# A change to a kernel

A Trainium2 kernel in Tile. Each change is traced through the code before it is run; then its result is given, and at the end why.

## The inputs

From the reference program:

~~~python
D_MODEL = 1024
BATCH = 1
SEQ = 1024
DEPTH = 2
FOX_HEADS = 8
FOX_HEAD_DIM = 64
FOX_WIDTH = FOX_HEADS * FOX_HEAD_DIM
RET_HEADS = 4
RET_HEAD_DIM = 128
RET_WIDTH = RET_HEADS * RET_HEAD_DIM
MIX_WIDTH = FOX_WIDTH + RET_WIDTH
IN_COLS = 3 * FOX_WIDTH + FOX_HEADS + 4 * RET_WIDTH
D_FF = 4 * D_MODEL
Q_BLOCK = 128
RET_CHUNK = 128
ROPE_BASE = 10000.0
LN_EPS = 1e-5
GN_EPS = 1e-5
DEEPNORM_ALPHA = (2 * DEPTH) ** 0.25
DEEPNORM_BETA = (8 * DEPTH) ** -0.25
kernel_name = "fox_retention_hybrid_deepnorm"
SPLITS = [FOX_WIDTH, 2 * FOX_WIDTH, 3 * FOX_WIDTH, 3 * FOX_WIDTH + FOX_HEADS,
          3 * FOX_WIDTH + FOX_HEADS + RET_WIDTH, 3 * FOX_WIDTH + FOX_HEADS + 2 * RET_WIDTH,
          3 * FOX_WIDTH + FOX_HEADS + 3 * RET_WIDTH]
_drawn_inputs = setup_inputs
def setup_inputs(seed: int = 0) -> dict:
    key = jax.random.key(seed)
    ks = jax.random.split(key, 12)
    f32 = jnp.float32
    x = jax.random.normal(ks[0], (BATCH, SEQ, D_MODEL), f32)
    w_in = jax.random.normal(ks[1], (DEPTH, D_MODEL, IN_COLS), f32) * D_MODEL ** -0.5
    col = jnp.arange(IN_COLS)
    is_value = (((col >= SPLITS[1]) & (col < SPLITS[2]))
                | ((col >= SPLITS[5]) & (col < SPLITS[6])))
    w_in = w_in * jnp.where(is_value, DEEPNORM_BETA, 1.0).astype(f32)
    w_out = jax.random.normal(ks[2], (DEPTH, MIX_WIDTH, D_MODEL), f32) * (MIX_WIDTH ** -0.5 * DEEPNORM_BETA)
    w_ff1 = jax.random.normal(ks[3], (DEPTH, D_MODEL, D_FF), f32) * (D_MODEL ** -0.5 * DEEPNORM_BETA)
    w_ff2 = jax.random.normal(ks[4], (DEPTH, D_FF, D_MODEL), f32) * (D_FF ** -0.5 * DEEPNORM_BETA)
    ln1_g = 1.0 + 0.02 * jax.random.normal(ks[5], (DEPTH, D_MODEL), f32)
    ln1_b = 0.02 * jax.random.normal(ks[6], (DEPTH, D_MODEL), f32)
    ln2_g = 1.0 + 0.02 * jax.random.normal(ks[7], (DEPTH, D_MODEL), f32)
    ln2_b = 0.02 * jax.random.normal(ks[8], (DEPTH, D_MODEL), f32)
    b_forget = jax.random.uniform(ks[9], (DEPTH, FOX_HEADS), f32, 1.0, 5.0)
    ret_gn_g = 1.0 + 0.02 * jax.random.normal(ks[10], (DEPTH, RET_HEADS, RET_HEAD_DIM), f32)
    return {"x": x, "w_in": w_in, "w_out": w_out, "w_ff1": w_ff1, "w_ff2": w_ff2,
            "ln1_g": ln1_g, "ln1_b": ln1_b, "ln2_g": ln2_g, "ln2_b": ln2_b,
            "b_forget": b_forget, "ret_gn_g": ret_gn_g}
def setup_inputs(seed=0):
    import zlib
    import numpy as np
    out = dict(_drawn_inputs(seed))
    spreads = {}
    factors = {'ret_gn_g': 8.0}
    for name, (base, spread) in spreads.items():
        noise = np.random.default_rng([zlib.crc32(name.encode()), seed]).standard_normal(out[name].shape)
        drawn = base * np.exp(spread * noise) if base else spread * noise
        out[name] = __import__('jax').numpy.asarray(drawn.astype(out[name].dtype))
    for name, factor in factors.items():
        out[name] = (out[name] * factor).astype(out[name].dtype)
    return out
~~~

## The kernel

This version passes the check below. Parts that the changes do not touch are left out, as marked.

~~~python
from contextlib import ExitStack
import numpy as np
import concourse.bass as bass
import concourse.tile as tile
from concourse import mybir
from concourse._compat import with_exitstack
F32 = mybir.dt.float32
F32R = mybir.dt.float32r
BF16 = mybir.dt.bfloat16
AF = mybir.ActivationFunctionType
ALU = mybir.AluOpType
PSUM = bass.MemoryType.PSUM
DRAM = bass.MemoryType.DRAM
P = 128
S = 1024
D = 1024
L = 2
FH, FD = 8, 64
RH, RD = 4, 128
NT = S // P
C_FQ, C_FK, C_FV = 0, 512, 1024
C_RQ, C_RK, C_RV, C_RG = 1544, 2056, 2568, 3080
ALPHA = (2 * L) ** 0.25
EPS = 1e-5
NEG = -1.0e30
BIG = 3.0e38
NM = 32
PRODUCTS = (1, 6, 2, 7, 5, 4, 3)
E_AHEAD = 4
E_STAGE = 4
E_RING = 6
E_GROUP = 4
E_EARLY = 4
LEAD = 6
TR_LAG = 2
LEAD_ORDER = (0, None, 1, None, 2, None, 3, None, 0, 1, 2, 3, 4, 5, 4, 5)
SPAN = 3.0
HALF_ROOM = 56
ACT_SLOTS = 11
RING = 4
AHEAD = 2
SC_BUFS = 4
PT_BUFS = 3
DEPTH = 2
LAG = 5
FILL = (18, 18, 18, 18, 18, 18, 4, 4)
QK_STEPS = 36
def _consts():
    half = RD // 2
    inv = np.float32(10000.0) ** (-np.arange(half, dtype=np.float32) / np.float32(half))
    ang = np.arange(S, dtype=np.float32)[:, None] * inv.astype(np.float32)[None, :]
    rope = np.stack([np.cos(ang), np.sin(ang)], axis=1).astype(np.float32)
    eye = np.eye(P, dtype=np.float32)
    j, i = np.meshgrid(np.arange(P), np.arange(P), indexing="ij")
    keep = (j <= i).astype(np.float32)
    neg = np.where(i <= j, 0.0, NEG).astype(np.float32)
    tok = np.arange(S, dtype=np.float64)
    gam = 1.0 - 2.0 ** (-5.0 - np.arange(RH, dtype=np.float64))
    gq = gam[None, :] ** (tok[:, None] - S / 2)
    gk = gam[None, :] ** (S / 2 - tok[:, None]) * RD**-0.5
    def cols(g):
        return g.astype(np.float32).reshape(NT, P, RH).transpose(1, 0, 2).reshape(P, NT * RH)
    cst = np.concatenate([eye, keep, keep, neg, cols(gq), cols(gk)], axis=1)
    return np.ascontiguousarray(cst), np.ascontiguousarray(rope)
@with_exitstack
def hybrid_trunk(ctx: ExitStack, tc, x, w_in, w_out, w_ff1, w_ff2, ln1_g, ln1_b, ln2_g, ln2_b,
                 b_forget, ret_gn_g, cst_d, rope_d, out):
    nc = tc.nc
    A, V, G, PE, SP = nc.scalar, nc.vector, nc.gpsimd, nc.tensor, nc.sync
    cp = ctx.enter_context(tc.tile_pool(name="cp", bufs=1))
    sp = ctx.enter_context(tc.tile_pool(name="sp", bufs=1))
    act = ctx.enter_context(tc.tile_pool(name="act", bufs=ACT_SLOTS))
    wp = ctx.enter_context(tc.tile_pool(name="wp", bufs=RING))
    dp = ctx.enter_context(tc.tile_pool(name="dp", bufs=1, space=DRAM))
    ps_mm = ctx.enter_context(tc.tile_pool(name="psmm", bufs=2, space=PSUM))
    ps_qk = ctx.enter_context(tc.tile_pool(name="psqk", bufs=2, space=PSUM))
    ps_tr = ctx.enter_context(tc.tile_pool(name="pstr", bufs=2, space=PSUM))
    ps_pv = ctx.enter_context(tc.tile_pool(name="pspv", bufs=2, space=PSUM))
    cst = cp.tile([P, 576], F32, tag="cst", name="cst")
    SP.dma_start(cst, cst_d)
    ident = cst[:, 0:128]
    keep2 = cst[:, 128:384]
    gq = cst[:, 512:544]
    gk = cst[:, 544:576]
    ibf = cp.tile([P, P], BF16, tag="ibf", name="ibf")
    V.tensor_copy(ibf, ident)
    mbf = cp.tile([P, P], BF16, tag="mbf", name="mbf")
    V.tensor_copy(mbf, cst[:, 384:512])
    half = cp.tile([P, HALF_ROOM], F32, tag="half", name="half")[:, 0:2]
    V.memset(half, -0.5)
    def small(shape, tag, bufs=2):
        return sp.tile(shape, F32, tag=tag, name=nm(tag), bufs=bufs)
    q_d = dp.tile([FH, 2, FD, S], F32R, tag="q_d", name="q_d")
    k_d = dp.tile([FH, 2, FD, S], F32R, tag="k_d", name="k_d")
    v_d = dp.tile([S, FH, 2, FD], F32R, tag="v_d", name="v_d")
    c_d = dp.tile([FH, S], F32, tag="c_d", name="c_d")
    r_d = dp.tile([S, RH * RD], F32, tag="r_d", name="r_d")
    x_d = dp.tile([S, D], F32, tag="x_d", name="x_d")
    x1_d = dp.tile([S, D], F32, tag="x1_d", name="x1_d")
    h_d = [dp.tile([P, 7, 512], F32, tag=f"h_d{j}", name=f"h_d{j}") for j in range(NM // 2)]
    t_d = [dp.tile([P, 4, 512], F32, tag=f"t_d{j}", name=f"t_d{j}") for j in range(NM // 2)]
    uid = [0]
    def nm(s):
        uid[0] += 1
        return f"{s}_{uid[0]}"
    rot = [0]
    def bank():
        rot[0] += 1
        if rot[0] % 2:
            return ps_mm.tile([P, 512], F32, tag="mm", name=nm("mm"))
        return ps_qk.tile([P, 512], F32, tag="qk", name=nm("qk"))
    def banks(n):
        pools = ((ps_tr, "tr"), (ps_pv, "pv")) if n % 2 == 0 else ((ps_mm, "mm"), (ps_qk, "qk"))
        return [q.tile([P, 512], F32, tag=t, name=nm(t)) for q, t in pools for _ in range(2)]
    waiting = []
    def defer(n, fn):
        waiting.append([n, fn])
    def tick():
        now = []
        for it in waiting:
            it[0] -= 1
            if it[0] <= 0:
                now.append(it)
        for it in now:
            waiting.remove(it)
        for it in now:
            it[1]()
    def settle():
        while waiting:
            tick()
    def split(hi, lo, src, scale=1.0):
        if scale == 1.0:
            A.copy(hi, src)
            V.tensor_tensor(lo, src, hi.bitcast(F32), op=ALU.subtract)
        else:
            A.mul(hi, src, scale)
            V.scalar_tensor_tensor(lo, src, scale, hi.bitcast(F32), op0=ALU.mult, op1=ALU.subtract)
    specs, order, ends = {}, [], []
    def spec(key, ap):
        specs[key] = ap
        order.append(key)
    for l in range(L):
        wi = w_in[l].rearrange("(k p) c -> p k c", p=P)
        wo = w_out[l].rearrange("(k p) c -> p k c", p=P)
        def block(name, c0, n):
            for g in range(2):
                spec((l, name, g), wi[:, 4 * g : 4 * g + 4, c0 : c0 + n])
        block("va", C_FV, 256)
        block("vb", C_FV + 256, 264)
        for r in range(2):
            for name, c0 in (("rq", C_RQ), ("rk", C_RK), ("rg", C_RG), ("rv", C_RV)):
                block((name, r), c0 + 256 * r, 256)
        for p in range(FH // 2):
            for name, c0 in (("fq", C_FQ), ("fk", C_FK)):
                spec((l, name, p), wi[:, :, c0 + 128 * p : c0 + 128 * p + 128])
        for ch in range(2):
            for c in (4, 6, 0, 2):
                spec((l, "wo", ch, c), wo[:, c : c + 2, 512 * ch : 512 * ch + 512])
        ends.append(len(order))
    place = {k: n for n, k in enumerate(order)}
    loaded, emitted, odd_home = {}, [0], [None]
    def load_next(after=None):
        key = order[emitted[0]]
        emitted[0] += 1
        src = specs[key]
        _, kk, cc = src.shape
        odd = key[1] == "vb"
        home, two = (odd_home[0], 1) if odd else (wp, 2)
        tags = ("vst", f"vhi{key[2]}", f"vlo{key[2]}") if odd else ("wst", "whi", "wlo")
        st = home.tile([P, kk, cc], F32, tag=tags[0], name=nm(tags[0]), bufs=two)
        if after is not None:
            V.tensor_copy(st[0:1, 0, 0:1], after)
        SP.dma_start(st, src)
        hi = home.tile([P, kk, cc], F32R, tag=tags[1], name=nm(tags[1]))
        lo = home.tile([P, kk, cc], F32R, tag=tags[2], name=nm(tags[2]))
        split(hi, lo, st)
        loaded[key] = (hi, lo)
    def weight(*key):
        while emitted[0] < min(ends[key[0]], place[key] + 1 + AHEAD):
            load_next()
        return loaded.pop(key)
    def mm3(ps, lhs, rhs, ks, first=True, last=True):
        n = len(ks)
        for i, k in enumerate(ks):
            for j, (a, b) in enumerate(((1, 0), (0, 1), (0, 0))):
                PE.matmul(ps, lhs(a, k), rhs(b, k), start=first and i == 0 and j == 0,
                          stop=last and i == n - 1 and j == 2)
    class Tokens:
        def __init__(self, pool, tag):
            self.t = {}
            self.pool, self.tag = pool, tag
        def tile(self, part, g, h):
            key = (part, g, h)
            if key not in self.t:
                self.t[key] = self.pool.tile([P, 4, 512], F32R, tag=self.tag, name=nm(self.tag))
            return self.t[key]
        def at(self, part, k, t0, n):
            t = self.t[(part, k // 4, t0 // 512)]
            return t[:, k % 4, t0 % 512 : t0 % 512 + n]
    def transpose_in(dst, src, tt, groups=2, banks_of=None):
        for g in range(groups):
            if banks_of is None:
                tr = ps_tr.tile([P, 4, P], F32, tag="tr", name=nm("tr"))
            else:
                tr = banks_of().rearrange("p (a b) -> p a b", b=P)
            for j in range(4):
                PE.transpose(tr[:, j, :], src[:, (4 * g + j) * P : (4 * g + j + 1) * P], ident)
            o = (tt % 4) * P
            split(dst.tile(0, g, tt // 4)[:, :, o : o + P], dst.tile(1, g, tt // 4)[:, :, o : o + P], tr)
    def transpose_half(srcs, scale, bias, dst):
        for kk in range(4):
            for k in (kk, kk + 4):
                tr = ps_tr.tile([P, 4, P], F32, tag="tr", name=nm("tr"))
                for i, src in enumerate(srcs):
                    PE.transpose(tr[:, i, :], src[:, k * P : (k + 1) * P], ident)
                A.activation(dst[k // 4][:, kk, :], tr.rearrange("p a b -> p (a b)"), AF.Identity,
                             bias=bias[:, k : k + 1], scale=scale[:, k : k + 1])
            yield kk
    def rstd_of(mv, n):
        sd = small([P, 2], "sd")[:, 0:n]
        G.tensor_scalar(sd, mv[:, :, 1], EPS, 1.0, op0=ALU.add, op1=ALU.mult)
        rs = small([P, 2], "rs")[:, 0:n]
        G.tensor_tensor(rs, sd, half[:, 0:n], op=ALU.pow)
        nb = small([P, 2], "nb")[:, 0:n]
        V.scalar_tensor_tensor(nb, mv[:, :, 0], -1.0, rs, op0=ALU.mult, op1=ALU.mult)
        return rs, nb
    def layernorm(z, st, g, b):
        mv = small([P, 1, 2], "mv")
        V.bn_aggr(mv[:, 0, :], st)
        V.scalar_tensor_tensor(z, z, mv[:, 0, 0:1], g, op0=ALU.subtract, op1=ALU.mult)
        sd = small([P, 2], "sd")[:, 0:1]
        G.tensor_scalar(sd, mv[:, :, 1], EPS, 1.0, op0=ALU.add, op1=ALU.mult)
        rs = small([P, 2], "rs")[:, 0:1]
        G.tensor_tensor(rs, sd, half[:, 0:1], op=ALU.pow)
        V.scalar_tensor_tensor(z, z, rs, b, op0=ALU.mult, op1=ALU.add)
    def layernorm_halves(z, st, g, b, dst):
# ... lines 237 to 248 left out
    def rows(ap, n):
        return ap.partition_broadcast(n)
    def project_values(l, xT, pool, prepare, z):
        wv = [weight(l, "va", g) for g in range(2)]
        def store(ps, t0, nt, h0):
            vt = pool.tile([P, nt, 4, 2, FD], F32R, tag="vt", name=nm("vt"), bufs=2)
            src = ps.rearrange("p (a b d) -> p a b d", b=2, d=FD)
            v4 = vt.rearrange("p t (a b) s d -> p (t a) (b s) d", b=2)
            split(v4[:, :, 0:4:3, :], v4[:, :, 1:3, :], src)
            dst = v_d[t0 * P : (t0 + nt) * P, h0 : h0 + 4, :, :]
            SP.dma_start(dst.rearrange("(t p) h s d -> p t (h s d)", p=P).bitcast(F32),
                         vt.rearrange("p t h s d -> p t (h s d)").bitcast(F32))
# ... lines 261 to 276 left out
    def forget_sums(z, pool):
        zf = z.rearrange("p t h -> p (t h)")
        n = NT * FH
        def t(name):
            return pool.tile([P, n], F32, tag=name, name=nm(name), bufs=1)
        na, e, u, d, ru, ln, sp = (t(s) for s in ("f_na", "f_e", "f_u", "f_d", "f_ru", "f_ln", "f_sp"))
# ... lines 283 to 290 left out
        V.scalar_tensor_tensor(sp, zf, 0.0, ln, op0=ALU.min, op1=ALU.subtract)
        ones = pool.tile([FH, 512], F32, tag="ones", name=nm("ones"), bufs=1)
        V.memset(ones, 1.0)
        sums = pool.tile([FH, S], F32, tag="f_c", name=nm("f_c"), bufs=1)
        def finish():
            for g in range(2):
                tr = ps_tr.tile([FH, 512], F32, tag="tr", name=nm("tr"))
                for j in range(4):
                    tt = 4 * g + j
                    PE.transpose(tr[:, j * P : (j + 1) * P], sp[:, tt * FH : (tt + 1) * FH], ident)
                V.tensor_tensor_scan(sums[:, 512 * g : 512 * g + 512], ones, tr,
                                     0.0 if g == 0 else sums[:, 511:512], op0=ALU.mult, op1=ALU.subtract)
            SP.dma_start(c_d, sums)
        defer(2, finish)
    def retention(l, r, xT, pool, cos, sin, gn, steps):
        def project(name):
            w = [weight(l, (name, r), g) for g in range(2)]
            for tp in range(NT // 2):
                ps = bank()
                for j in range(2):
                    mm3(ps[:, 256 * j : 256 * j + 256], lambda a, k: xT.at(a, k, (2 * tp + j) * P, P),
                        lambda b, k: w[k // 4][b][:, k % 4, :], range(8))
                yield tp, ps
                tick()
                steps[0] += 1
                if steps[0] % 2 == 0:
                    weight_sums(l, steps[0] // 2 - 1, ps)
        def rotate(name, gt, natural):
            trans = []
            def turn(nat):
                tr = ps_tr.tile([P, 2, 2, P], F32, tag="tr", name=nm("tr"))
                for h in range(2):
                    for j in range(2):
                        PE.transpose(tr[:, h, j, :], nat[:, j, h].rearrange("p a d -> p (a d)"), ident)
                tq = pool.tile([P, 2, 2, P], F32, tag="t" + name, name=nm("t" + name), bufs=4)
                A.copy(tq, tr)
                trans.append(tq)
            for tp, ps in project(name):
                p4 = ps.rearrange("p (t h a d) -> p t h a d", t=2, h=2, a=2)
                ra = pool.tile([P, 2, 2, 2, 64], F32, tag="ra", name=nm("ra"), bufs=2)
                rb = pool.tile([P, 2, 2, 2, 64], F32, tag="rb", name=nm("rb"), bufs=2)
# ... lines 332 to 339 left out
                nat = pool.tile([P, 2, 2, 2, 64], F32, tag="n" + name, name=nm("n" + name), bufs=4 if natural is not None else 2)
# ... lines 341 to 351 left out
        for tp, ps in project("rg"):
            gt = pool.tile([P, 2, 256], F32, tag="gt", name=nm("gt"), bufs=4)
# ... lines 354 to 358 left out
        def scores(tp, j, vt):
            tt = 2 * tp + j
            pa = ps_tr.tile([P, 512], F32, tag="tr", name=nm("tr"))
            for h in range(2):
                PE.matmul(pa[:, h * P : h * P + P], kT[tp][:, h, j, :], qT[tp][:, h, j, :], start=True, stop=True)
            if tt < NT - 1:
                for h in range(2):
                    PE.matmul(pa[:, 256 + h * P : 256 + h * P + P], kn[tp][:, j, h].rearrange("p a d -> p (a d)"),
                              vt[:, j, h, :], start=True, stop=True)
            inner = pool.tile([P, 256], F32, tag="inner", name=nm("inner"), bufs=2)
            V.tensor_tensor(inner, pa[:, 0:256], keep2, op=ALU.mult)
            if tt < NT - 1:
                states[tt + 1] = pool.tile([P, 256], F32, tag="state", name=nm("state"), bufs=3)
# ... lines 372 to 376 left out
        def outputs(tp, j, vt, inner):
            tt = 2 * tp + j
            po = ps_pv.tile([P, 512], F32, tag="pv", name=nm("pv"))
            for h in range(2):
                hs = slice(h * P, h * P + P)
                PE.matmul(po[:, hs], inner[:, hs], vt[:, j, h, :], start=True, stop=tt == 0)
                if tt > 0:
                    PE.matmul(po[:, hs], qT[tp][:, h, j, :], states[tt][:, hs], start=False, stop=True)
            st = small([P, 2, 6], "rst")
            mv = small([P, 2, 2], "rmv")
# ... lines 387 to 390 left out
            on = pool.tile([P, 256], F32, tag="on", name=nm("on"), bufs=2)
# ... lines 392 to 396 left out
        def core(tp, vt):
            inner = [scores(tp, j, vt) for j in range(2)]
            defer(1, lambda: [outputs(tp, j, vt, inner[j]) for j in range(2)])
        for tp, ps in project("rv"):
            vt = pool.tile([P, 2, 2, P], F32, tag="rvt", name=nm("rvt"), bufs=3)
            A.copy(vt.rearrange("p a b c -> p (a b c)"), ps)
            defer(2, lambda tp=tp, vt=vt: core(tp, vt))
    def project_qk(l, p, xT, pool=None):
        for name, dst, scale in (("fq", q_d, FD**-0.5), ("fk", k_d, 1.0)):
            w = weight(l, name, p)
            for hf in range(2):
                ps = ps_mm.tile([P, 512], F32, tag="mm", name=nm("mm"))
# ... lines 409 to 411 left out
                if pool is not None and hf == 1:
                    ev = pool.tile([P, 2, 512], F32R, tag="ev2", name=nm("ev"), bufs=1)
                else:
                    ev = wp.tile([P, 2, 512], F32R, tag="ev", name=nm("ev"), bufs=1)
# ... lines 416 to 421 left out
    def ret_transposes(mr, pool):
        for tt in range(NT):
            t = pool.tile([P, RH * RD], F32, tag="rl", name=nm("rl"), bufs=1)
            SP.dma_start(t, r_d[tt * P : tt * P + P, :])
            transpose_in(mr, t, tt, groups=1)
            yield
    def attention(pool, mixes, fill, need, take):
        pv, heads, sums, rels, pvq = {}, {}, {}, {}, []
        def load(h):
            qs = pool.tile([P, S], F32R, tag="qs", name=nm("qs"), bufs=2)
            SP.dma_start(qs.bitcast(F32), q_d[h].rearrange("s d n -> (s d) n").bitcast(F32))
            ks = []
            for part in range(2):
                kt = pool.tile([P, S], F32R, tag=f"ks{part}", name=nm("ks"), bufs=2)
                for a in range(2):
                    SP.dma_start(kt[64 * a : 64 * a + 64].bitcast(F32), k_d[h, part].bitcast(F32))
                ks.append(kt)
            vp = pool.tile([P, NT, P], F32R, tag="vp", name=nm("vp"), bufs=2)
            SP.dma_start(vp.bitcast(F32), v_d[:, h].rearrange("(t p) s d -> p t (s d)", p=P).bitcast(F32))
            heads[h] = (qs, ks, vp)
        def load_bias(h):
            ncb = pool.tile([P, S], F32, tag="ncb", name=nm("ncb"), bufs=1)
            SP.dma_start(ncb, rows(c_d[h], P))
            ref = small([P, 4], "ref")
            G.tensor_scalar(ref, ncb.rearrange("p (a b) -> p a b", b=256)[:, :, 0], -1.0, 1.0, op0=ALU.mult, op1=ALU.mult)
            sums[h] = (ncb, ref)
        def bias(h, qq):
            ncb, ref = sums[h]
            n = 256 * (qq + 1)
            rel = pool.tile([P, n], F32, tag=f"rel{qq}", name=nm("rel"), bufs=1)
            G.tensor_scalar(rel[:, 0:n], ncb[:, 0:n], ref[:, qq : qq + 1], 1.0, op0=ALU.add, op1=ALU.mult)
            rels[(h, qq)] = rel
        def front(h, qq, probs):
            qs, ks, _ = heads[h]
            n = 256 * (qq + 1)
            rel = rels.pop((h, qq))
            for rb in (2 * qq, 2 * qq + 1):
                ne = (rb + 1) * P
                sc = pool.tile([P, n], F32, tag=f"sc{qq}", name=nm("sc"), bufs=2)
                mx = None
                nw = max(ne, 256)
                cw = 512 if nw <= 512 or nw % 256 == 0 else nw // 2
                for c0 in range(0, nw, cw):
                    w = min(cw, nw - c0)
                    we = min(w, ne - c0)
                    ps = ps_qk.tile([P, 512], F32, tag="qk", name=nm("qk"))
                    last = c0 + w == nw
                    for part in range(2):
                        PE.matmul(ps[:, 0:w], qs[:, rb * P : rb * P + P], ks[part][:, c0 : c0 + w],
                                  start=part == 0, stop=part == 1 and not last)
                    if last:
                        o = rb * P - c0
                        PE.matmul(ps[:, o : o + P], ibf, mbf, start=False, stop=True)
                    m2 = small([P, 1], "mx", 6)
                    V.tensor_tensor_reduce(out=sc[:, c0 : c0 + we], in0=ps[:, 0:we], in1=rel[:, c0 : c0 + we], scale=-1.0,
                                           scalar=BIG if mx is None else mx, op0=ALU.add, op1=ALU.min, accum_out=m2)
                    mx = m2
                    if not last:
                        yield
                sm = small([P, 1], "sm", 4)
                A.activation(sc[:, 0:ne], sc[:, 0:ne], AF.Exp, bias=mx, scale=-1.0, accum_out=sm)
                ri = small([P, 1], "ri", 4)
                V.reciprocal(ri, sm)
                G.tensor_scalar(sc[:, 0:ne], sc[:, 0:ne], ri, 1.0, op0=ALU.mult, op1=ALU.mult)
                probs.append(sc)
                yield
        def back(h, qq, probs):
            for jp in range(qq + 1):
                diag = jp == qq
                tr = ps_tr.tile([P, 4, P], F32, tag="tr", name=nm("tr"))
                js = (2 * jp + 1, 2 * jp) if diag else (2 * jp, 2 * jp + 1)
                for i, j in enumerate(js):
                    for rb in range(2):
                        if diag and i == 0 and rb == 0:
                            continue
                        PE.transpose(tr[:, 2 * i + rb, :], probs[rb][:, j * P : j * P + P], ident)
                pt = [pool.tile([P, 4, P], F32R, tag=f"pt{a}", name=nm("pt"), bufs=PT_BUFS) for a in range(2)]
                f = 1 if diag else 0
                if diag:
                    for a in range(2):
                        G.memset(pt[a][:, 0, :].bitcast(F32), 0.0)
                split(pt[0][:, f:4, :], pt[1][:, f:4, :], tr[:, f:4, :])
                pvq.append((h, qq, jp, js, pt))
                yield
                if len(pvq) > LAG:
                    values(*pvq.pop(0))
                    yield
        def values(h, qq, jp, js, pt):
            p, e = h // 2, h % 2
            diag = jp == qq
            hq = qq // 2
            if (h, hq) not in pv:
                pv[(h, hq)] = ps_pv.tile([P, 512], F32, tag="pv", name=nm("pv"))
            ob = pv[(h, hq)]
            vp = heads[h][2]
            for i, j in enumerate(js):
                for b in range(2):
                    PE.matmul(ob[:, (qq % 2) * 256 : (qq % 2) * 256 + 256], vp[:, j, :], pt[b][:, 2 * i : 2 * i + 2, :],
                              start=qq % 2 == 0 and jp == 0 and i == 0 and b == 0,
                              stop=qq % 2 == 1 and diag and i == 1 and b == 1)
            if qq % 2 == 1 and diag:
                if p not in mixes:
                    mixes[p] = act.tile([P, 2, S], F32R, tag="act", name=nm("mix"))
                m = mixes[p]
                own = slice(64 * e, 64 * e + 64)
                oth = slice(64 - 64 * e, 128 - 64 * e)
                hs = slice(512 * hq, 512 * hq + 512)
                ot = pool.tile([P, 512], F32, tag="ot", name=nm("ot"), bufs=1)
                A.copy(ot[own], ob[oth])
                V.tensor_tensor(ot[own], ot[own], ob[own], op=ALU.add)
                split(m[own, 0, hs], m[own, 1, hs], ot[own])
        steps = [(h, qq) for h in range(FH) for qq in range(4)]
        def merge(gens):
            counts = [n for n, _ in gens]
            done = [0] * len(gens)
            live = [n > 0 for n in counts]
            while any(live):
                i = min((i for i in range(len(gens)) if live[i]), key=lambda i: (done[i] + 0.5) / counts[i] * (SPAN if i == 1 else 1.0))
                done[i] += 1
                if next(gens[i][1], gens) is gens:
                    live[i] = False
        def fronts(st, probs):
            h, qq = st
            return (2 * (1 + qq // 2), front(h, qq, probs))
        probs = {st: [] for st in steps}
        load(0)
        load_bias(0)
        for j in range(DEPTH + 1):
            bias(*steps[j])
        for j in range(DEPTH):
            merge([fronts(steps[j], probs[steps[j]])])
        for i, st in enumerate(steps):
            h, qq = st
            n = fill(h, qq)
            if h + 1 < FH:
                if qq == 0:
                    if h % 2 == 1:
                        need((h + 1) // 2)
                    load(h + 1)
                if qq == 3 - DEPTH:
                    load_bias(h + 1)
            gens = [(2 * (qq + 1), back(h, qq, probs[st]))]
            if i + DEPTH < len(steps):
                nx = steps[i + DEPTH]
                gens.append(fronts(nx, probs[nx]))
            if n:
                gens.append((n, take(n)))
            merge(gens)
            if i + DEPTH + 1 < len(steps):
                bias(*steps[i + DEPTH + 1])
        while pvq:
            values(*pvq.pop(0))
    def layer(l, xT, nxt):
        src = x if l == 0 else x_d
        with tc.tile_pool(name=f"p1_{l}", bufs=1, reuse_waits="tile") as pool:
            cos = pool.tile([P, NT, 64], F32, tag="cos", name=nm("cos"))
            sin = pool.tile([P, NT, 64], F32, tag="sin", name=nm("sin"))
            rp = rope_d.rearrange("(t p) s d -> p t s d", p=P)
            gn = pool.tile([P, RH * RD], F32, tag="gn", name=nm("gn"))
            staged = {}
            def fetch(tp):
                xs = act.tile([P, 2, D], F32, tag="act", name=nm("xs"))
                for j in range(2):
                    SP.dma_start(xs[:, j, :], x[(2 * tp + j) * P : (2 * tp + j + 1) * P, :])
                staged[tp] = xs
            def prepare(tp):
                if l == 0 and tp < NT // 2:
                    for j in range(2):
                        transpose_in(xT, staged[tp][:, j, :], 2 * tp + j)
            if l == 0:
                fetch(0)
                load_next()
                load_next()
                for tp in range(1, NT // 2):
                    fetch(tp)
                prepare(0)
            SP.dma_start(cos, rp[:, :, 0, :])
            SP.dma_start(sin, rp[:, :, 1, :])
            SP.dma_start(gn, rows(ret_gn_g[l].rearrange("h d -> (h d)"), P))
            z = pool.tile([P, NT, FH], F32, tag="z", name=nm("z"), bufs=1)
            with tc.tile_pool(name=f"p1v_{l}", bufs=1, reuse_waits="tile") as odd_home[0]:
                project_values(l, xT, pool, prepare, z)
            with tc.tile_pool(name=f"p1r_{l}", bufs=1, reuse_waits="tile") as part:
                forget_sums(z, part)
                steps = [0]
                for r in range(2):
                    retention(l, r, xT, part, cos, sin, gn, steps)
                for _ in project_qk(l, 0, xT):
                    pass
                settle()
        mix = {}
        mr = Tokens(act, "act")
        with tc.tile_pool(name=f"p2_{l}", bufs=1, reuse_waits="tile") as pool:
            def rest():
                for p in range(1, FH // 2):
                    yield from project_qk(l, p, xT, pool)
                yield from ret_transposes(mr, pool)
            work = rest()
            done = [0, 0.0]
            def fill(h, qq):
                done[1] += FILL[h] * (qq + 1) / 10
                return max(0, int(done[1]) - done[0])
            def take(n):
                for _ in range(n):
                    done[0] += 1
                    next(work, None)
                    yield
            def need(p):
                while done[0] < QK_STEPS * p:
                    done[0] += 1
                    next(work, None)
            attention(pool, mix, fill, need, take)
            for _ in work:
                pass
        def mixed(part, c, t0, n):
            if c < 4:
                return mix[c][:, part, t0 : t0 + n]
            return mr.at(part, c - 4, t0, n)
        right = {}
        def wide(name):
            return act.tile([P, 4, 512], F32R, tag="act", name=nm(name))
        with tc.tile_pool(name=f"p3_{l}", bufs=1, reuse_waits="tile") as outer:
            for p in (1, 2):
                right[p] = [outer.tile([P, 4, 512], F32R, tag=f"x{p}{part}", name=nm("xop")) for part in range(2)]
            raw = {}
            with tc.tile_pool(name=f"p3a_{l}", bufs=1, reuse_waits="tile") as pool:
                acc = []
                for tt in range(NT):
                    if tt < 6:
                        a = pool.tile([P, D], F32, tag=f"acc{tt}", name=nm("acc"))
                    else:
                        if tt == 6:
                            pair = act.tile([P, 2, D], F32, tag="act", name=nm("acc"))
                        a = pair[:, tt - 6, :]
                    SP.dma_start(a, src[tt * P : (tt + 1) * P, :])
                    acc.append(a)
                gT = small([P, 8], "gT", 1)
                bT = small([P, 8], "bT", 1)
                SP.dma_start(gT, ln1_g[l].rearrange("(k p) -> p k", p=P))
                SP.dma_start(bT, ln1_b[l].rearrange("(k p) -> p k", p=P))
                stats = small([P, NT, 2, 6], "stats", 1)
                def turn(hf):
                    for g in range(2):
                        raw[(g, hf)] = act.tile([P, 4, 512], F32, tag="act", name=nm("xraw"))
                    return transpose_half([acc[4 * hf + i] for i in range(4)], gT, bT, [raw[(g, hf)] for g in range(2)])
                def first_half():
                    for kk in turn(0):
                        if kk % 2 == 1:
                            c2 = slice(kk - 1, kk + 1)
                            for g, p in enumerate((1, 2)):
                                split(right[p][0][:, c2], right[p][1][:, c2], raw[(g, 0)][:, c2])
                def done(tt, ch, ps):
                    zz = acc[tt][:, 512 * ch : 512 * ch + 512]
                    V.scalar_tensor_tensor(zz, zz, ALPHA, ps, op0=ALU.mult, op1=ALU.add)
                    V.bn_stats(stats[:, tt, ch, :], zz)
                def norm(tt):
                    mv = small([P, 1, 2], "mv")
                    V.bn_aggr(mv[:, 0, :], stats[:, tt])
                    rs, nb = rstd_of(mv, 1)
                    A.activation(acc[tt], acc[tt], AF.Identity, bias=nb, scale=rs)
                    A.dma_start(x1_d[tt * P : (tt + 1) * P, :], acc[tt])
                    if tt == 3:
                        defer(2, first_half)
                ps = banks(1) + banks(0)
                order_c = (4, 6, 0, 2)
                for c in order_c:
                    w = weight(l, "wo", 0, c)
                    for tt in range(NT):
                        mm3(ps[tt], lambda a, k: mixed(a, k, tt * P, P), lambda b, k: w[b][:, k - c, :], (c, c + 1),
                            c == order_c[0], c == order_c[-1])
                        if c == order_c[-1]:
                            done(tt, 0, ps[tt])
                w = {c: weight(l, "wo", 1, c) for c in order_c}
                for tt in range(NT):
                    ps = bank()
                    for c in order_c:
                        mm3(ps, lambda a, k: mixed(a, k, tt * P, P), lambda b, k: w[c][b][:, k - c, :], (c, c + 1),
                            c == order_c[0], c == order_c[-1])
                    done(tt, 1, ps)
                    norm(tt)
                    tick()
                settle()
                begin, main = feed_forward_in(l, raw, right, outer)
                begin(turn(1))
            with tc.tile_pool(name=f"p4_{l}", bufs=1, reuse_waits="tile") as pool:
                operands = Operands(l)
                main(pool, operands)
        with tc.tile_pool(name=f"p5_{l}", bufs=1, reuse_waits="tile") as operands.pool:
            feed_forward_out(l, operands, nxt)
    def feed_forward_in(l, raw, right, outer):
        w1 = w_ff1[l].rearrange("(k p) c -> p k c", p=P)
        NJ = NM // 2
        def wide(name):
            return act.tile([P, 4, 512], F32R, tag="act", name=nm(name))
        def low(n):
            return (wp.tile([P, 4 * n, P], F32R, tag="whi", name=nm("whi")),
                    wp.tile([P, 4 * n, P], F32R, tag="wlo", name=nm("wlo")))
        def lead_weights(j):
            st = wp.tile([P, 8, P], F32, tag="wst", name=nm("wst"), bufs=2)
            SP.dma_start(st, w1[:, :, 256 * j : 256 * j + P])
            hi, lo = low(2)
            split(hi, lo, st)
            return {1: (hi[:, 0:4], lo[:, 0:4]), 2: (hi[:, 4:8], lo[:, 4:8])}
        def pair_weights(j, ops):
            st = []
            for g in range(2):
                t = wp.tile([P, 4, 256], F32, tag="wst", name=nm("wst"), bufs=2)
                SP.dma_start(t, w1[:, 4 * g : 4 * g + 4, 256 * j : 256 * j + 256])
                st.append(t)
            a11, a21, a12, a22 = (t[:, :, P * m : P * m + P] for t in st for m in range(2))
            if 1 not in ops:
                hi, lo = low(2)
                for g, a in enumerate((a11, a12)):
                    split(hi[:, 4 * g : 4 * g + 4], lo[:, 4 * g : 4 * g + 4], a)
                    ops[g + 1] = (hi[:, 4 * g : 4 * g + 4], lo[:, 4 * g : 4 * g + 4])
            s = act.tile([P, 4, 4, P], F32, tag="act", name=nm("ws"))
            V.tensor_tensor(s[:, 2], a21, a22, op=ALU.add)
            V.tensor_tensor(s[:, 0], s[:, 2], a11, op=ALU.subtract)
            V.tensor_tensor(s[:, 1], a11, a21, op=ALU.subtract)
            V.tensor_tensor(s[:, 3], a12, s[:, 0], op=ALU.subtract)
            for g, names in enumerate(((6, 7), (5, 3))):
                hi, lo = low(2)
                split(hi, lo, s[:, 2 * g : 2 * g + 2].rearrange("p a b c -> p (a b) c"))
                for i, n in enumerate(names):
                    ops[n] = (hi[:, 4 * i : 4 * i + 4], lo[:, 4 * i : 4 * i + 4])
            hi, lo = low(1)
            split(hi, lo, a22)
            ops[4] = (hi, lo)
            return ops
        def product(p, ps, ops, first, last):
            for k in range(4):
                for n, (a, b) in enumerate(((1, 0), (0, 1), (0, 0))):
                    PE.matmul(ps, ops[p][a][:, k, :], right[p][b][:, k, :], start=first and k == 0 and n == 0,
                              stop=last and k == 3 and n == 2, skip_group_check=True)
        def square(dst):
            A.activation(dst, dst, AF.Relu)
            A.activation(dst, dst, AF.Square)
        def piece(tag, bufs):
            return (outer if tag in ("c11", "s1") else pools[0]).tile([P, 512], F32, tag=tag, name=nm(tag), bufs=bufs)
        def corner(ps):
            c11 = piece("c11", LEAD)
            A.activation(c11, ps, AF.Relu)
            A.activation(c11, c11, AF.Square)
            return c11
        def lead(j):
            ops = lead_weights(j)
            yield
            ps = bank()
            product(1, ps, ops, True, True)
            s1 = piece("s1", LEAD)
            A.copy(s1, ps)
            yield
            product(2, ps, ops, False, True)
            begun[j] = (s1, corner(ps))
            yield
        def sums(half):
            c = slice(2 * half, 2 * half + 2)
            b11, b12, b21, b22 = (raw[k][:, c] for k in ((0, 0), (0, 1), (1, 0), (1, 1)))
            V.tensor_tensor(b11, b12, b11, op=ALU.subtract)
            V.tensor_tensor(b12, b22, b12, op=ALU.subtract)
            def part(p, src):
                split(right[p][0][:, c], right[p][1][:, c], src)
            part(3, b22)
            part(7, b12)
            part(5, b11)
            V.tensor_tensor(b11, b22, b11, op=ALU.subtract)
            part(6, b11)
            V.tensor_tensor(b21, b21, b11, op=ALU.subtract)
            part(4, b21)
        begun, ready, pools = {}, {}, []
        def begin(turning):
            leads = [lead(j) for j in range(LEAD)]
            next(leads[0])
            next(leads[1])
            with tc.manual_schedule(engines={mybir.EngineType.PE}):
                for n, what in enumerate(LEAD_ORDER):
                    if n + 2 < LEAD:
                        next(leads[n + 2])
                    if what is None:
                        kk = next(turning)
                        if kk == 1:
                            for p in (3, 7, 5, 6, 4):
                                right[p] = [wide("xop") for _ in range(2)]
                            sums(0)
                        if kk == 3:
                            sums(1)
                    else:
                        next(leads[what])
            ready[0] = pair_weights(0, {1: None, 2: None})
        def main(j, pool, operands):
            ops = ready.pop(j)
            if j + 1 < NJ:
                ready[j + 1] = pair_weights(j + 1, {1: None, 2: None} if j + 1 < LEAD else {})
            rest = pool.tile([P, 3, 512], F32, tag="rest", name=nm("rest"), bufs=2)
            c12, c22, c21 = (rest[:, i, :] for i in range(3))
            ps = banks(j)
            if j in begun:
                s1, c11 = begun.pop(j)
            else:
                product(1, ps[0], ops, True, True)
                s1 = piece("s1", LEAD)
                A.copy(s1, ps[0])
# ... lines 824 to 843 left out
            t = pool.tile([P, 4, 512], F32, tag="hs", name=nm("hs"))
# ... lines 845 to 851 left out
        def rest_of(pool, operands):
            pools.append(pool)
            for j in range(NJ):
                main(j, pool, operands)
        return begin, rest_of
    def weight_sums(l, j, after):
        w2 = w_ff2[l].rearrange("(j m p) d -> j p m d", m=2, p=P)
        wr = act.tile([P, 2, D], F32, tag="act", name=nm("wr"))
        V.tensor_copy(wr[0:1, 0, 0:1], after[0:1, 0:1])
        SP.dma_start(wr, w2[j])
        t = act.tile([P, 4, 512], F32, tag="act", name=nm("ts"))
        b11, b12, b21, b22 = (wr[:, m, 512 * h : 512 * h + 512] for m in range(2) for h in range(2))
        V.tensor_tensor(t[:, 0, :], b12, b11, op=ALU.subtract)
        V.tensor_tensor(t[:, 2, :], b22, b12, op=ALU.subtract)
        V.tensor_tensor(t[:, 1, :], b22, t[:, 0, :], op=ALU.subtract)
        V.tensor_tensor(t[:, 3, :], b21, t[:, 1, :], op=ALU.subtract)
        SP.dma_start(t_d[j], t)
    class Operands:
        def __init__(self, l):
            w2 = w_ff2[l].rearrange("(j m p) (h d) -> j p m h d", m=2, p=P, h=2)
            self.left = {1: 0, 2: 1, 4: 2, 5: 3, 6: 4, 7: 5, 3: 6}
            self.right = {1: lambda j: w2[j][:, 0, 0], 2: lambda j: w2[j][:, 1, 0], 3: lambda j: w2[j][:, 1, 1],
                          4: lambda j: t_d[j][:, 3], 5: lambda j: t_d[j][:, 0], 6: lambda j: t_d[j][:, 1],
                          7: lambda j: t_d[j][:, 2]}
            self.todo = [(p, j) for p in PRODUCTS for j in range(NM // 2)]
            self.ready, self.sent, self.pool = {}, 0, None
        def ahead(self, n):
            while self.sent < min(len(self.todo), n):
                p, j = self.todo[self.sent]
                early = self.sent < 2 * E_EARLY
                if early and self.sent % 4 < 2:
                    st = wp.tile([P, 2, 512], F32, tag="wst", name=nm("est"), bufs=2)
                elif early:
                    if self.sent % 2 == 0:
                        self.two = act.tile([P, 4, 512], F32, tag="act", name=nm("est"))
                    st = self.two[:, 2 * (self.sent % 2) : 2 * (self.sent % 2) + 2, :]
                else:
                    st = self.pool.tile([P, 2, 512], F32, tag="est", name=nm("est"), bufs=E_STAGE)
                SP.dma_start(st[:, 0, :], h_d[j][:, self.left[p], :])
                SP.dma_start(st[:, 1, :], self.right[p](j))
                if self.sent < E_EARLY:
                    both = act.tile([P, 4, 512], F32R, tag="act", name=nm("eboth"))
                    hi, lo = both[:, 0:2, :], both[:, 2:4, :]
                elif early:
                    hi = wp.tile([P, 2, 512], F32R, tag="whi", name=nm("ehi"))
                    lo = wp.tile([P, 2, 512], F32R, tag="wlo", name=nm("elo"))
                else:
                    hi = self.pool.tile([P, 2, 512], F32R, tag="ehi", name=nm("ehi"), bufs=E_RING)
                    lo = self.pool.tile([P, 2, 512], F32R, tag="elo", name=nm("elo"), bufs=E_RING)
                split(hi, lo, st)
                self.ready[(p, j)] = (hi, lo)
                self.sent += 1
        def take(self, p, j):
            self.ahead(self.todo.index((p, j)) + 1 + E_AHEAD)
            return self.ready.pop((p, j))
    def feed_forward_out(l, operands, nxt):
        NJ = NM // 2
        keep = operands.pool
        def affine(gd, bd, after):
            g = keep.tile([P, D], F32, tag="lg", name=nm("lg"))
            b = keep.tile([P, D], F32, tag="lb", name=nm("lb"))
            for t in (g, b):
                V.tensor_copy(t[0:1, 0:1], after)
            SP.dma_start(g, rows(gd[l], P))
            SP.dma_start(b, rows(bd[l], P))
            return g, b
# ... lines 918 to 920 left out
        def residual(tp, after):
# ... lines 922 to 924 left out
            if tp == 2:
                a = keep.tile([P, 2, D], F32, tag="acc", name=nm("acc"))
            else:
                a = act.tile([P, 2, D], F32, tag="act", name=nm("acc"))
# ... lines 929 to 939 left out
        def triple(ps, i, ops, first, last):
            for n, (x_, y) in enumerate(((1, 0), (0, 1), (0, 0))):
                PE.matmul(ps, ops[x_][:, 0, i * P : i * P + P], ops[y][:, 1, :], start=first and n == 0,
                          stop=last and n == 2, skip_group_check=True)
        def product(p, ps, first, last, done):
            group = E_GROUP if p == PRODUCTS[-1] else 1
            for j0 in range(0, NJ, group):
                ops = [operands.take(p, j) for j in range(j0, j0 + group)]
                for j in range(j0, j0 + group):
                    if (p, j) in hooks:
# ... lines 950 to 957 left out
        def z(half, i, dh):
            tt = i if half == 2 else i + 4
            return acc[tt // 2][:, tt % 2, 512 * dh : 512 * dh + 512], tt
        def big(name):
            return act.tile([P, 4, 512], F32, tag="act", name=nm(name))
        def scaled_plus(zz, other):
            V.scalar_tensor_tensor(zz, zz, ALPHA, other, op0=ALU.mult, op1=ALU.add)
# ... lines 965 to 993 left out
        def add(half, dh, ps):
            def go(i):
                zz, _ = z(half, i, dh)
                V.tensor_tensor(zz, zz, ps[i], op=ALU.add)
                if dh == (0 if half == 2 else 1):
                    tt = z(half, i, dh)[1]
                    if half == 2:
                        defer(1 + 2 * i, lambda: finish(tt))
                    else:
                        finish(tt)
            return go
# ... lines 1005 to 1014 left out
_INS = ['x', 'w_in', 'w_out', 'w_ff1', 'w_ff2', 'ln1_g', 'ln1_b', 'ln2_g', 'ln2_b', 'b_forget', 'ret_gn_g']
def kernel(**inputs):
# ... lines 1017 to 1020 left out
    def put(name, a):
        arrays[name] = a
        args.append(nc.dram_tensor(name, a.shape, mybir.dt.from_np(a.dtype), kind="ExternalInput").ap())
# ... lines 1024 to 1029 left out
    args.append(nc.dram_tensor("out_0_dram", (S, D), F32, kind="ExternalOutput").ap())
    with tile.TileContext(nc, schedule_with_timeline_sim=True) as tc:
        hybrid_trunk(tc, *args)
    r = _run(nc, [arrays], core_ids=[0])
    return r.results[0]["out_0_dram"].reshape(1, S, D)
~~~

## The check

Each version is built for the chip and then run in the instruction-level simulator with its race detector on. The run must end, and the outputs must be finite and agree with the reference within bounds. A version can fail by a data race, a semaphore race, a deadlock, NaN or inf, wrong values, a read of memory that it has not written, or a refusal by the build. The simulator fills memory that was never written with NaN and refuses most reads of bytes that still belong to an earlier tile. Tile gives a tile its slot at its first write; tiles of one tag take their slots in the order in which the code first writes them, while other ready work may be reordered; a deadlock over slots is found when the kernel is built.

## Change 1, to the kernel above

~~~diff
--- before.py
+++ after.py
@@ -43,7 +43,7 @@
 PT_BUFS = 3
 DEPTH = 2
 LAG = 5
-FILL = (18, 18, 18, 18, 18, 18, 4, 4)
+FILL = (36, 18, 18, 18, 18, 3, 3, 3)
 QK_STEPS = 36
 def _consts():
     half = RD // 2
@@ -630,7 +630,8 @@
                 while done[0] < QK_STEPS * p:
                     done[0] += 1
                     next(work, None)
-            attention(pool, mix, fill, need, take)
+            with tc.manual_schedule(engines={mybir.EngineType.PE}):
+                attention(pool, mix, fill, need, take)
             for _ in work:
                 pass
         def mixed(part, c, t0, n):
~~~

### Trace

1. The diff, in order.
 - Hunk 1: `FILL` goes from `(18, 18, 18, 18, 18, 18, 4, 4)` to `(36, 18, 18, 18, 18, 3, 3, 3)`. It sets how many steps of `work` are taken per head. Those steps issue `project_qk` (tag `mm`, `ev`, `ev2`) and `ret_transposes` (tag `tr`, `rl`, `act`).
 - Hunk 2: `attention(...)` is wrapped in `tc.manual_schedule(engines={mybir.EngineType.PE})`. It touches every TensorE instruction in attention, hence PSUM tags `qk` (2), `tr` (2), `pv` (2), `mm` (2), and the tiles those matmuls release, among them `pt0`, `pt1`, `sc*`, `qs`, `ks*`, `vp`.

2. `FILL`: does `load(h+1)` still follow its projections? `need((h + 1) // 2)` runs at h = 1, 3, 5 and loops `while done[0] < QK_STEPS * p`. Head 0 adds 36·(1+2+3+4)/10 = 36, so `done[0]` is about 36 before h = 1. By h = 3 the total is 72, and by h = 5 it is 108. Any rounding shortfall is made up by `need` itself, so the count cannot fall behind.

3. `FILL` sum: 36+72+9 = 117 against 116 before. If three pairs take 36 steps each, with eight transposes after, work is 116 steps. A surplus call is `next(work, None)`, which is harmless, and `for _ in work` drains any remainder. `project_qk` is partly left out, so its step count is not verified here, but neither line depends on it for completion.

4. `manual_schedule` on TensorE. The same construct encloses the `LEAD_ORDER` loop in `begin`, where the code spells out a matmul and transpose sequence by hand. Read that way, it keeps TensorE instructions in the order the code issues them, while other engines may still be reordered. Question: is attention's issue order free of slot cycles?

5. `front` first. `sc{qq}` has 2 buffers, and `front(h, qq)` allocates two. `front(1, 0)` is issued in step i = 2; `back(0, 0)` read the earlier `sc0` tiles in step i = 0. The readers precede the new writers in code order. For `qk`, each bank is read by `V.tensor_tensor_reduce` right after its matmuls, with no later TensorE instruction needed. No cycle there.

6. `back` next. Each jp allocates one `tr` bank (2 slots) and one `pt0`/`pt1` pair (`PT_BUFS = 3`). The split moves `tr` into `pt`, and then `pvq.append(...)`. The reader of `pt` is `values`, called in `back` only under `if len(pvq) > LAG` with `LAG = 5`. So the first `values` is issued after the sixth append.

7. Running it by hand, numbering entries: step (0,0) gives entry 0; step (0,1) gives 1, 2; step (0,2) gives 3, 4, 5. After entry 5, `len(pvq)` is 6 and `values` of entry 0 is issued. Issue order on TensorE is therefore transposes 0, 1, 2, 3, 4, 5, then values 0, with fronts and projections interleaved.

8. Slots for `pt`: entries 0, 1, 2 take all three. Entry 3's first write (the `G.memset` if diagonal, else the split) must wait until entry 0's `pt` is released, and its last readers are the matmuls of values 0.

9. Slots for `tr`: 0→A, 1→B, 2→A, 3→B, 4→A, 5→B. Transposes 5 need B back from entry 3, which frees it once split 3 has read it. Split 3 writes `pt` of entry 3, which waits for values 0. Values 0 stand after transposes 5 in the fixed TensorE order. The ring closes: transposes 5 → split 3 → values 0 → transposes 5.

10. Could something break the ring? `ret_transposes` uses `tr` only late in `work`, and an extra `tr` user would only tighten it. `A.copy` and the subtract in `split` both write `pt`, so neither can read all of `tr` without the slot. No other call of `values` precedes; `while pvq` is after the loop. Before the change, TensorE could issue values 0 as soon as split 0 was done, ahead of transposes 3 to 5, which is how `LAG` 5 lived with three buffers.

11. Memory order and operands are otherwise unchanged: no new name, shape or operand appears, so no race or unwritten read arises from these hunks.

12. Weighing: the `FILL` change is benign. The fixed TensorE order makes a slot cycle in the third step of head 0, on any schedule, because six `pt` entries must be outstanding with three slots and two `tr` banks. Such a slot deadlock should be found at the build. The one assumption is that `manual_schedule` holds code order. Forecast: deadlock.

Verdict before the run: it deadlocks (chance of passing: 5 in 100).

### Result

The version deadlocked.

~~~text
DeadlockException: Deadlock detected!
Tile gT_3384_17960 (needed by I-17962, InstDMACopy from kernel.py::661) is waiting for a slot of tag 'gT' of pool 'sp' (bufs=1); all of that tag's slots are held by gT_1280_6405.
Tile bT_3385_17961 (needed by I-17963, InstDMACopy from kernel.py::662) is waiting for a slot of tag 'bT' of pool 'sp' (bufs=1); all of that tag's slots are held by bT_1281_6406.
Tile vp_605_4098 (needed by I-4099, InstDMACopy from kernel.py::440) is waiting for a slot of tag 'vp' of pool 'p2_0' (bufs=2); all of that tag's slots are held by vp_470_3638, vp_499_3706.
Tile rl_1074_5715 (needed by I-5716, InstDMACopy from kernel.py::425) is waiting for a slot of tag 'rl' of pool 'p2_0' (bufs=1); all of that tag's slots are held by rl_1051_5641.
Tile whi_613_4118 (needed by I-4120, InstTensorCopy from kernel.py::133) is waiting for a slot of tag 'whi' of pool 'wp' (bufs=4); all of that tag's slots are held by whi_421_3391, whi_461_3559, whi_501_3710, whi_564_3926.
Tile wst_811_4817 (needed by I-4818, InstDMACopy from kernel.py::173) is waiting for a slot of tag 'wst' of pool 'wp' (bufs=2); all of that tag's slots are held by wst_612_4116, wst_711_4466.
Tile pt_548_3861 (needed by I-3863, InstTensorCopy from kernel.py::133) is waiting for a slot of tag 'pt0' of pool 'p2_0' (bufs=3); all of that tag's slots are held by pt_505_3722, pt_525_3782, pt_528_3796.
Tile ncb_727_4510 (needed by I-4511, InstDMACopy from kernel.py::444) is waiting for a slot of tag 'ncb' of pool 'p2_0' (bufs=1); all of that tag's slots are held by ncb_628_4160.
Tile tr_553_3886 (needed by I-3887, InstMatmult from kernel.py::497) is waiting for a slot of tag 'tr' of pool 'pstr' (bufs=2); all of that tag's slots are held by tr_547_3856, tr_550_3871.
Tile rel_650_4237 (needed by I-4238, InstTensorScalarPtr from kernel.py::452) is waiting for a slot of tag 'rel0' of pool 'p2_0' (bufs=1); all of that tag's slots are held by rel_546_3851.
[cut]
~~~

## Trying a fix

Step 9 found this ring: pt_548 is entry 3's tile, refused while pt_505, pt_525 and pt_528 are held, and tr_553 is transposes 5, refused behind tr_547 and tr_550. The fixed TensorE order sets it off; values must be issued sooner, and lowering LAG needs no extra SBUF.

~~~diff
--- before.py
+++ after.py
@@ -43,5 +43,5 @@
 PT_BUFS = 3
 DEPTH = 2
-LAG = 5
+LAG = 3
 FILL = (36, 18, 18, 18, 18, 3, 3, 3)
 QK_STEPS = 36
~~~

With LAG 3, values n-3 follow transposes n. Transposes n need split n-2 at the latest, which needs values n-5, already issued; even split n-1 needs only values n-4, so the interleaved ret_transposes cannot close the ring. Accumulation order, flags and buffer sizes stay. The remaining risk is another slot cycle under the fixed order, perhaps through the partly left-out project_qk or the act slots, though the printed uses run forward. Chance of passing: 86 in 100.

The patched version passed the check.

The run confirms that `LAG = 3` opens the ring with the wrapper and the new `FILL` kept; the patched version was not run on a chip. It cures the fault for the check. It gives up two entries of distance between transposes and `values`. "values must be issued sooner" is too narrow: by the printed lines `PT_BUFS = 4` would also open this ring, at a cost in SBUF. It was not run, and with `LAG = 5` it leaves another: where `ret_transposes` takes a `tr` bank between transposes n and values n-5, its transposes wait for split n-1, which then needs values n-5, written after them. The argument about `ret_transposes` was not tested alone.

## Why change 1 failed

The deciding rule is read from how the code uses the construct, and the message fits it: inside `tc.manual_schedule(engines={mybir.EngineType.PE})`, matmuls and transposes are ordered as written. A TensorE consumer that frees a slot must therefore stand ahead of any TensorE instruction that waits, even through another engine, for that slot.

In the passing kernel the same `LAG`, `PT_BUFS` and two `tr` banks stood, but without the wrapper `values` of entry 0 could be placed ahead of later transposes.

On a chip. The build stops while the instructions are being ordered, so no program exists and nothing reaches a chip.

The trace in hindsight. Steps 7 to 9 decided it, and they hold: the order of entries 0 to 5, the three `pt` slots and the two `tr` banks.

Step 4 rested on a reading of `manual_schedule`, and step 12 named it as the one assumption; the deadlock, and the pass once the lag was shortened, agree with code order being held. Step 3 rested partly on `project_qk`, partly left out; the patched version keeps the new `FILL` and passes, so that doubt closes for the check. No second fault showed.

To carry over. When a manual schedule fixes TensorE to code order around a lagged consumer, count how many producer steps are written before the first consumer, and check that count against the slots of each tag that only the consumer frees, plus the PSUM slots that back up behind them.
